# A change to a kernel

A Trainium2 kernel in raw Bass. Each change is traced through the code before it is run; then its result is given, and at the end why.

## The inputs

From the reference program:

~~~python
D_MODEL = 2048
BATCH = 1
SEQ = 256
DEPTH = 1
EPS = 1e-6
CONV_A_WIDTH = D_MODEL
CONV_A_K = 3
SSM_EXPAND = 2
SSM_D_INNER = SSM_EXPAND * D_MODEL
SSM_HEAD_DIM = 64
SSM_HEADS = SSM_D_INNER // SSM_HEAD_DIM
SSM_GROUPS = 8
SSM_STATE = 128
SSM_CONV_K = 4
SSM_CONV_DIM = SSM_D_INNER + 2 * SSM_GROUPS * SSM_STATE
SSM_CHUNK = 128
SSM_NORM_GROUP = SSM_D_INNER // SSM_GROUPS
D_FF = -(-(8 * D_MODEL) // (3 * 256)) * 256
OFF_GATE_A = 0
OFF_GATE_B = D_MODEL
OFF_A = 2 * D_MODEL
OFF_Z = OFF_A + 3 * CONV_A_WIDTH
OFF_XBC = OFF_Z + SSM_D_INNER
OFF_DT = OFF_XBC + SSM_CONV_DIM
IN_COLS = OFF_DT + SSM_HEADS
kernel_name = "hybrid_shortconv_ssd_gated_block"
_drawn_inputs = setup_inputs
def setup_inputs(seed: int = 0) -> dict:
    key = jax.random.key(seed)
    ks = jax.random.split(key, 20)
    L, D = DEPTH, D_MODEL
    f32 = jnp.float32
    def nrm(k, shape, fan_in):
        return jax.random.normal(k, shape, f32) * (fan_in ** -0.5)
    def gain(k, shape):
        return 1.0 + 0.02 * jax.random.normal(k, shape, f32)
    dt0 = jnp.exp(jax.random.uniform(ks[7], (L, SSM_HEADS), f32) * (np.log(0.1) - np.log(0.001)) + np.log(0.001))
    dt_bias = dt0 + jnp.log(-jnp.expm1(-dt0))
    a_log = jnp.log(jax.random.uniform(ks[8], (L, SSM_HEADS), f32, 1.0, 16.0))
    return {
        "x": jax.random.normal(ks[0], (BATCH, SEQ, D), f32),
        "norm_mix_g": gain(ks[1], (L, D)),
        "w_in": nrm(ks[2], (L, D, IN_COLS), D),
        "conv_a_w": nrm(ks[3], (L, CONV_A_K, CONV_A_WIDTH), CONV_A_K),
        "w_out_a": nrm(ks[4], (L, CONV_A_WIDTH, D), CONV_A_WIDTH),
        "ssm_conv_w": nrm(ks[5], (L, SSM_CONV_K, SSM_CONV_DIM), SSM_CONV_K),
        "ssm_conv_b": 0.02 * jax.random.normal(ks[6], (L, SSM_CONV_DIM), f32),
        "dt_bias": dt_bias,
        "a_log": a_log,
        "d_skip": gain(ks[9], (L, SSM_HEADS)),
        "ssm_norm_g": gain(ks[10], (L, SSM_D_INNER)),
        "w_out_ssm": nrm(ks[11], (L, SSM_D_INNER, D), SSM_D_INNER),
        "w_o": nrm(ks[12], (L, D, D), D),
        "norm_ffn_g": gain(ks[13], (L, D)),
        "w_ffn_gate": nrm(ks[14], (L, D, D_FF), D),
        "w_ffn_up": nrm(ks[15], (L, D, D_FF), D),
        "w_ffn_down": nrm(ks[16], (L, D_FF, D), D_FF),
        "norm_final_g": gain(ks[17], (D,)),
    }
def setup_inputs(seed=0):
    import zlib
    import numpy as np
    out = dict(_drawn_inputs(seed))
    spreads = {}
    factors = {'ssm_conv_b': 4.327,
     'd_skip': 7.763,
     'ssm_norm_g': 5.948,
     'norm_ffn_g': 4.508,
     'norm_final_g': 2.825}
    for name, (base, spread) in spreads.items():
        noise = np.random.default_rng([zlib.crc32(name.encode()), seed]).standard_normal(out[name].shape)
        drawn = base * np.exp(spread * noise) if base else spread * noise
        out[name] = __import__('jax').numpy.asarray(drawn.astype(out[name].dtype))
    for name, factor in factors.items():
        out[name] = (out[name] * factor).astype(out[name].dtype)
    return out
~~~

## The kernel

This version passes the check below. Parts that the changes do not touch are left out, as marked.

~~~python
import concourse.bass as bass
from concourse import mybir
from contextlib import ExitStack
import numpy as np
FP32 = mybir.dt.float32
FP32R = mybir.dt.float32r
ALU = mybir.AluOpType
ACT = mybir.ActivationFunctionType
P = 128
D_MODEL = 2048
SEQ = 256
EPS = 1e-6
D_INNER = 2 * D_MODEL
HEAD_DIM = 64
HEADS = D_INNER // HEAD_DIM
# ... lines 16 to 18 left out
CONV_DIM = D_INNER + 2 * GROUPS * STATE
CONV_K = 4
CONV_A_K = 3
D_FF = -(-(8 * D_MODEL) // (3 * 256)) * 256
# ... lines 23 to 26 left out
OFF_XBC = OFF_Z + D_INNER
OFF_DT = OFF_XBC + CONV_DIM
COLS = 512
TILES = COLS // P
KP = 2
SLOTS = 4
CHUNKS = SEQ // P
KD = D_MODEL // P
KF = D_FF // P
NP_D = KD // KP
NP_I = 2 * KD // KP
# ... lines 38 to 43 stand in the diff
PC_MIX_G = PC_CONV_B + CONV_TILES
PC_CONV_A = PC_MIX_G + KD
PC_SSM_G = PC_CONV_A + CONV_A_K * KD
PC_FFN_G = PC_SSM_G + 2 * KD
PC_ALL = PC_FFN_G + KD
PC_TABLES = -(-PC_ALL // P)
# ... lines 50 to 55 left out
N_F = N_O + BLK_D * NP_D
N_DN = N_F + BLK_F * 2 * NP_D
N_END = N_DN + BLK_D * NP_F
def hybrid_block_kernel(nc, x, norm_mix_g, w_in, conv_a_w, w_out_a, ssm_conv_w, ssm_conv_b, dt_bias,
# ... lines 60 to 62 left out
    with ctx:
# ... lines 64 to 72 left out
        Q, R, CO, W = 80, 168, 184, 189
        params = at("params", CO, [P, PC_ALL])
        ident = at("ident", CO + 1.5, [P, P])
        upto = at("upto", CO + 2, [P, P])
        after = at("after", CO + 2.5, [P, P], FP32R)
        after_f = at("after_f", CO + 3, [P, P])
        row_part = at("row_part", CO + 4.5, [P, CHUNKS, BLK_D])
        zero = at("zero", CO + 4.75, [P, 1])
        root = at("root", CO + 4.75 + 1 / 16, [P, 1])
        row_sum = at("row_sum", CO + 3.5, [P, CHUNKS])
        row_ms = at("row_ms", CO + 3.5 + 1 / 16, [P, CHUNKS])
        row_rms = at("row_rms", CO + 3.5 + 2 / 16, [P, CHUNKS])
        row_rstd = at("row_rstd", CO + 3.5 + 3 / 16, [P, CHUNKS])
# ... lines 86 to 91 left out
        par_rows = at("par_rows", Q + 32, [P, PC_TABLES, P])
        dtw_raw = at("dtw_raw", Q + 34, [P, KD, HEADS])
# ... lines 94 to 98 left out
        bias_b = at("bias_b", Q + 52, [P, HEADS])
        alog_b = at("alog_b", Q + 52.25, [P, HEADS])
# ... lines 101 to 105 left out
        S = Q + 64
# ... lines 107 to 120 left out
        skip_b = at("skip_b", S + 38.25, [P, HEADS])
# ... lines 122 to 137 left out
        h_tok = at("h_tok", R, [P, CHUNKS, D_MODEL])
        x_res = at("x_res", Q, [P, CHUNKS, D_MODEL])
        junk = at("junk", W + 8, [P, COLS])
        ff = at("ff", Q, [P, KF, 2, SEQ], FP32R)
        final_b = at("final_b", W + 10, [P, D_MODEL])
        y_out = at("y_out", 48, [P, CHUNKS, D_MODEL])
        ps = ctx.enter_context(nc.psum_tensor("ps", [P, 8, 512], FP32))
        def sem(name):
            return ctx.enter_context(nc.semaphore(name))
        weights_landed = [sem(f"weights_landed{s}") for s in range(SLOTS)]
        weights_hi, weights_split, weights_used = sem("weights_hi"), sem("weights_split"), sem("weights_used")
        x_landed = [sem(f"x_landed{c}") for c in range(CHUNKS)]
        x2_landed = sem("x2_landed")
        rows_landed, heads_landed, dtw_landed = sem("rows_landed"), sem("heads_landed"), sem("dtw_landed")
        final_landed, out_stored = sem("final_landed"), sem("out_stored")
        masks_set, masks_ready, after_ready, pads_zero = sem("masks_set"), sem("masks_ready"), sem("after_ready"), sem("pads_zero")
        params_t, params_ready = sem("params_t"), sem("params_ready")
        nrm_sum, nrm_ms, nrm_rms, nrm_rstd = sem("nrm_sum"), sem("nrm_ms"), sem("nrm_rms"), sem("nrm_rstd")
        nrm_scaled, nrm_t, nrm_hi, nrm_lo = sem("nrm_scaled"), sem("nrm_t"), sem("nrm_hi"), sem("nrm_lo")
        root_ready, zero_set = sem("root_ready"), sem("zero_set")
        dtw_hi_ok, dtw_ready, dt_sums, dt_half_kept, dt_cols_kept, dt_raw = (
            sem("dtw_hi_ok"), sem("dtw_ready"), sem("dt_sums"), sem("dt_half_kept"), sem("dt_cols_kept"), sem("dt_raw"))
        dt_step, dt_exp, heads_exp = sem("dt_step"), sem("dt_exp"), sem("heads_exp")
        cs_ready, decays_ready = sem("cs_ready"), sem("decays_ready")
        acc_copied = sem("acc_copied")
        conv_first, conv_taps, conv_act = sem("conv_first"), sem("conv_taps"), sem("conv_act")
        b_t, b_kept, c_kept, cb_ready, cb_kept = sem("b_t"), sem("b_kept"), sem("c_kept"), sem("cb_ready"), sem("cb_kept")
        now_kept = sem("now_kept")
        z_kept, x_t, xprep = sem("z_kept"), sem("x_t"), sem("xprep")
        seg_in, seg_ready, seg_exp, mix_ready = sem("seg_in"), sem("seg_ready"), sem("seg_exp"), sem("mix_ready")
        y_first, y_second, state_kept, y_sum = sem("y_first"), sem("y_second"), sem("state_kept"), sem("y_sum")
        g_sq, g_ms, g_rms, g_scaled = sem("g_sq"), sem("g_ms"), sem("g_rms"), sem("g_scaled")
        yz_t, yz_hi, yz_lo = sem("yz_t"), sem("yz_hi"), sem("yz_lo")
        g_rstd = sem("g_rstd")
        gate_done, mb_done = sem("gate_done"), sem("mb_done")
        ac_kept, ch_done, a_first, a_taps = sem("ac_kept"), sem("ch_done"), sem("a_first"), sem("a_taps")
        ch_t, a_pre_kept, b_tok_kept, a_b_t = sem("ch_t"), sem("a_pre_kept"), sem("b_tok_kept"), sem("a_b_t")
        a_done, a_hi, a_lo = sem("a_done"), sem("a_hi"), sem("a_lo")
        val_part, val_done, val_t, out_hi, out_lo = (
            sem("val_part"), sem("val_done"), sem("val_t"), sem("out_hi"), sem("out_lo"))
# ... lines 178 to 183 stand in the diff
            return ps[:, b:b + 2, :].rearrange("p b (m t) -> p (b m) t", t=SEQ)
        def per_head(ap):
            return ap.unsqueeze(2).to_broadcast([P, HEADS_G, HEAD_DIM])
        def heads_of(ap):
# ... lines 188 to 194 left out
        parameter_loads, at_row = [], 0
        for r in rows:
            done = 0
            while done < r.shape[0]:
                n = min(r.shape[0] - done, P - at_row % P)
                parameter_loads.append((par_rows[at_row % P:at_row % P + n, at_row // P, :], r[done:done + n, :]))
# ... lines 201 to 203 left out
        def _(sp):
            def load(n, c, w, row0, col):
                s = c % SLOTS
                sp.dma_start(raw[s][:, :, :],
                             w[row0:row0 + KP * P, bass.ds(col, COLS)].rearrange("(k p) n -> p k n", p=P))\
# ... lines 209 to 222 stand in the diff
                           OFF_XBC + D_INNER + GROUPS * STATE + i * COLS)
            with sp.Fori(0, GROUPS) as g:
                load_block(N_G + g * (2 * NP_D), w_in[0], NP_D, OFF_XBC + g * COLS)
                load_block(N_G + g * (2 * NP_D) + NP_D, w_in[0], NP_D, OFF_Z + g * COLS)
            with sp.Fori(1, BLK_D + 1) as i:
                n = (N_OS - (NP_D + NP_I)) + i * (NP_D + NP_I)
                load_block(n, w_in[0], NP_D, (OFF_GATE_B - COLS) + i * COLS)
# ... lines 230 to 237 left out
            sp.wait_ge(weights_used, N_O)
            for c in range(CHUNKS):
                sp.dma_start(x_res[:, c, :], x_v[:, c, :]).then_inc(x2_landed, 16)
            sp.dma_start(final_b[:, :], norm_final_g.partition_broadcast(P)).then_inc(final_landed, 16)
            with sp.Fori(1, BLK_D) as i:
                load_block(N_O + i * NP_D, w_o[0], NP_D, i * COLS)
            with sp.Fori(0, BLK_F) as i:
                load_block(N_F + i * (2 * NP_D), w_ffn_gate[0], NP_D, i * COLS)
                load_block(N_F + i * (2 * NP_D) + NP_D, w_ffn_up[0], NP_D, i * COLS)
            with sp.Fori(0, BLK_D // 2) as i:
                for c in range(2 * NP_F):
                    sp.wait_ge(weights_split, N_DN + i * (2 * NP_F) + c - (SLOTS - 1))
# ... lines 250 to 256 stand in the diff
        def _(pool):
            nc.gpsimd.memset(zero[:, :], 0.0).then_inc(zero_set, 1)
            nc.gpsimd.memset(ident[:, :], 0.0).then_inc(masks_set, 1)
# ... lines 260 to 263 left out
            nc.gpsimd.affine_select(out=ident[:, :], in_=ident[:, :], compare_op=ALU.not_equal, fill=1.0,
# ... lines 265 to 267 left out
            nc.gpsimd.affine_select(out=after_f[:, :], in_=after_f[:, :], compare_op=ALU.is_gt, fill=0.0,
                                    base=0, pattern=[[-1, P]], channel_multiplier=1).then_inc(masks_ready, 1)
            pool.wait_ge(weights_used, N_A)
# ... lines 271 to 280 stand in the diff
                if not (isinstance(n, int) and n < SLOTS):
                    act.wait_ge(weights_used, n - (SLOTS - 1))
                nc.scalar.activation(w_hi[s][:, :, :], raw[s][:, :, :], ACT.Copy).then_inc(weights_hi, 1)
            def stream(n0, pieces, steps):
                for c in range(pieces):
                    hi(n0 + c, c)
                    for f in steps.get(c, []):
                        f()
            def both(a, b):
                return {k: a.get(k, []) + b.get(k, []) for k in sorted(set(a) | set(b))}
            act.wait_ge(zero_set, 1)
            nc.scalar.activation(root[:, :], zero[:, :], ACT.Sqrt).then_inc(root_ready, 1)
            for c in range(CHUNKS):
# ... lines 294 to 313 stand in the diff
                act.wait_ge(heads_landed, 48)
                nc.scalar.activation(anow_b[:, :], alog_b[:, :], ACT.Exp).then_inc(heads_exp, 1)
            def keep_dt_half():
                act.wait_ge(dt_sums, 1)
                nc.scalar.activation(dt_half[:, :], ps[0:HEADS, 7, SEQ:2 * SEQ], ACT.Copy).then_inc(dt_half_kept, 1)
# ... lines 319 to 321 left out
            def decays():
                act.wait_ge(cs_ready, 1)
                nc.scalar.activation(dec_end[:, :], ps[:, 7, 0:HEADS], ACT.Exp).then_inc(decays_ready, 1)
                nc.scalar.activation(dec_in[:, :], ps[:, 7, HEADS:2 * HEADS], ACT.Exp).then_inc(decays_ready, 1)
# ... lines 326 to 335 left out
            def conv_first_tap(q, tile):
                def f():
# ... lines 338 to 342 left out
                    for m in range(TILES):
                        nc.scalar.activation(
                            x_conv[:, m, :], x_pre[:, m, CONV_K - 1:CONV_K - 1 + SEQ], ACT.Identity,
                            scale=params[:, bass.ds(tile + (PC_CONV_W + (CONV_K - 1) * CONV_TILES + m), 1)],
                            bias=params[:, bass.ds(tile + (PC_CONV_B + m), 1)]).then_inc(conv_first, 1)
                return f
            def conv_silu(q, dst):
                def f():
# ... lines 351 to 353 left out
                    nc.scalar.activation(dst[:, :, :], x_conv[:, :, :], ACT.Silu).then_inc(conv_act, 1)
                return f
            def keep_b(i):
                def f():
                    act.wait_ge(b_t, i + 1)
                    nc.scalar.activation(b_first[:, TILES * i:TILES * (i + 1), :].rearrange("p g n -> p (g n)"),
                                         ps[:, 6, :], ACT.Copy).then_inc(b_kept, 1)
                return f
            def keep_c(i):
                def f():
                    act.wait_ge(conv_act, 2 * i + 2)
                    nc.scalar.activation(c_last[:, TILES * i:TILES * (i + 1), :], c_feat[:, :, P:2 * P],
                                         ACT.Copy).then_inc(c_kept, 1)
# ... lines 367 to 373 left out
            for i in range(2):
                n = N_BC + 2 * i * NP_D
                steps = {9: [copy_block(2 * i, n + NP_D, 0)],
# ... lines 377 to 383 stand in the diff
                stream(n, 2 * NP_D, steps)
            def now(g):
                def f():
# ... lines 387 to 390 left out
                    nc.scalar.activation(b_now[:, :], b_first[:, bass.ds(g, 1), :].rearrange("p a n -> p (a n)"),
                                         ACT.Copy).then_inc(now_kept, 1)
                    nc.scalar.activation(c_now[:, :], c_last[:, bass.ds(g, 1), :].rearrange("p a n -> p (a n)"),
                                         ACT.Copy).then_inc(now_kept, 1)
# ... lines 395 to 410 left out
            def keep_state(g):
                def f():
# ... lines 413 to 415 left out
                    nc.scalar.activation(state_sb[:, :], ps[:, 6, :], ACT.Copy).then_inc(state_kept, 1)
                return f
            def group_squares(g):
                def f():
                    for c in range(CHUNKS):
                        act.wait_ge(y_sum, 6 * g + 6)
                        nc.scalar.activation(z_act[:, c, :], y[:, c, :], ACT.Square,
                                             accum_out=grp_sum[:, c:c + 1]).then_inc(g_sq, 1)
# ... lines 424 to 484 left out
            def a_first_tap(i, first):
                def f():
# ... lines 487 to 496 left out
                    for m in range(TILES):
                        nc.scalar.activation(
                            a_conv[:, m, :], a_pre[:, m, CONV_A_K - 1:CONV_A_K - 1 + SEQ], ACT.Copy,
                            scale=params[:, bass.ds(TILES * i + (PC_CONV_A + (CONV_A_K - 1) * KD + m), 1)])\
# ... lines 501 to 529 left out
            def h_squares(c):
                def f():
                    for t in range(CHUNKS):
                        act.wait_ge(h_sum, 2 * c + t + 1)
                        if not (isinstance(c, int) and c == 0 and t == 0):
                            act.wait_ge(h_sq, 2 * c + t)
                        nc.scalar.activation(junk[:, :], h_tok[:, t, bass.ds(c * COLS, COLS)], ACT.Square,
                                             accum_out=row_part[:, t, bass.ds(c, 1)]).then_inc(h_sq, 1)
                return f
            def keep_h_hi(c):
                def f():
                    for m in range(TILES):
                        act.wait_ge(h_t, 2 * c + m // 2 + 1)
                        nc.scalar.activation(
                            normed[:, bass.ds(TILES * c + m, 1), 0, :].rearrange("p a t -> p (a t)"),
                            ps[:, 6 + m // 2, (m % 2) * SEQ:(m % 2 + 1) * SEQ], ACT.Copy,
                            scale=params[:, bass.ds(TILES * c + (PC_FFN_G + m), 1)]).then_inc(h_hi, 1)
# ... lines 547 to 552 left out
            def h_root():
                act.wait_ge(h_ms, 1)
                nc.scalar.activation(row_rms[:, :], row_ms[:, :], ACT.Sqrt).then_inc(h_rms, 1)
            def f_own(i, first=False):
                n = N_F + i * (2 * NP_D)
                freed = (BLK_D, val_part) if first else (i + BLK_D, val_done)
                return {10: [gate(ACT.Silu, n + NP_D, *freed, scale=row_rstd)]}
            stream(N_F, 2 * NP_D, both(both(o_last(BLK_D - 1), {8: [h_root]}), f_own(0, True)))
            with act.Fori(0, BLK_F - 1) as i:
                stream((N_F + 2 * NP_D) + i * (2 * NP_D), 2 * NP_D,
                       both({5: [keep_hi(ff, i, i + BLK_D)]}, f_own(i + 1)))
# ... lines 564 to 585 stand in the diff
                s = c % SLOTS
                dve.wait_ge(weights_hi, n + 1)
                nc.vector.tensor_tensor(w_lo[s][:, :, :], raw[s][:, :, :], w_hi[s][:, :, :].bitcast(FP32),
                                        ALU.subtract).then_inc(weights_split, 1)
            def stream(n0, pieces, steps):
                for c in range(pieces):
                    lo(n0 + c, c)
                    for f in steps.get(c, []):
                        f()
            def both(a, b):
                return {k: a.get(k, []) + b.get(k, []) for k in sorted(set(a) | set(b))}
            dve.wait_ge(masks_ready, 3)
            nc.vector.tensor_copy(after[:, :], after_f[:, :]).then_inc(after_ready, 1)
            for c in range(CHUNKS):
# ... lines 600 to 613 stand in the diff
                    dve.wait_ge(nrm_hi, 2 * b + 2)
                    for j in range(2):
                        t = 2 * b + j
                        nc.vector.scalar_tensor_tensor(
                            out=normed[:, t, 1, :], in0=ps[:, b, j * SEQ:(j + 1) * SEQ],
# ... lines 619 to 626 stand in the diff
                                        ALU.subtract).then_inc(dtw_ready, 1)
            def keep_dt_cols():
                dve.wait_ge(dt_half_kept, 1)
                nc.vector.tensor_tensor(dt_cols[:, :], ps[0:HEADS, 7, 0:SEQ], dt_half[:, :], ALU.add)\
# ... lines 631 to 641 left out
            def dt_argument():
                dve.wait_ge(dt_raw, 1)
                dve.wait_ge(heads_landed, 48)
# ... lines 645 to 670 left out
            def conv_tap(q, tile, j):
                def f():
                    before = 12 * q + 4 * (CONV_K - 2 - j)
                    for m in range(TILES):
# ... lines 675 to 678 left out
                        nc.vector.scalar_tensor_tensor(
                            out=x_conv[:, m, :], in0=x_pre[:, m, j:j + SEQ],
                            scalar=params[:, bass.ds(tile + (PC_CONV_W + j * CONV_TILES + m), 1)],
                            in1=x_conv[:, m, :], op0=ALU.mult, op1=ALU.add).then_inc(conv_taps, 1)
                return f
            def keep_cb(i):
                def f():
                    dve.wait_ge(cb_ready, i + 1)
                    for c in range(CHUNKS):
                        nc.vector.tensor_tensor(cb[:, TILES * i:TILES * (i + 1), c, :],
                                                ps[:, 6 + c, :].rearrange("p (g l) -> p g l", l=P),
                                                upto[:, :].unsqueeze(1).to_broadcast([P, TILES, P]), ALU.mult)\
# ... lines 691 to 693 left out
            def conv_steps(q, tile, s):
                return {s: [conv_tap(q, tile, 2)], s + 1: [conv_tap(q, tile, 1)], s + 2: [conv_tap(q, tile, 0)]}
            def c_steps(i):
                return both(conv_steps(2 * i + 1, C_TILE + TILES * i, 2), {9: [keep_cb(i)]})
# ... lines 698 to 704 stand in the diff
                stream(N_BC + 2 * i * NP_D, 2 * NP_D, steps)
            def seg_input(g, b):
                c, h = b // 2, HEADS_G * g + 4 * (b % 2)
                def f():
# ... lines 709 to 718 left out
            def seg_mix(g, b):
                def f():
                    dve.wait_ge(seg_exp, 4 * g + b + 1)
                    nc.vector.tensor_tensor(
                        mix[:, b, :, :], mix[:, b, :, :],
                        cb[:, bass.ds(g, 1), b // 2, :].to_broadcast([P, 4, P]), ALU.mult).then_inc(mix_ready, 1)
# ... lines 725 to 860 left out
            def oa_value(i, first):
                def f():
# ... lines 863 to 869 left out
                    nc.vector.tensor_tensor(val[:, :, :], val[:, :, :], merged_b[:, :, bass.ds(COLS * i, COLS)],
                                            ALU.add).then_inc(val_done, 1)
# ... lines 872 to 878 left out
            def sum_h(c):
                def f():
                    dve.wait_ge(weights_used, N_O + NP_D + c * NP_D)
                    dve.wait_ge(x2_landed, 16 * CHUNKS)
                    bank = 2 * (c % 2) if isinstance(c, int) else None
                    for t in range(CHUNKS):
                        nc.vector.tensor_tensor(h_tok[:, t, bass.ds(c * COLS, COLS)], ps[:, bank + t, :],
                                                x_res[:, t, bass.ds(c * COLS, COLS)], ALU.add).then_inc(h_sum, 1)
                return f
            def keep_h_lo(c):
                def f():
                    for m in range(TILES):
                        dve.wait_ge(h_hi, 4 * c + 2 * (m // 2) + 2)
                        nc.vector.scalar_tensor_tensor(
                            out=normed[:, TILES * c + m, 1, :],
                            in0=ps[:, 6 + m // 2, (m % 2) * SEQ:(m % 2 + 1) * SEQ],
                            scalar=params[:, PC_FFN_G + TILES * c + m:PC_FFN_G + TILES * c + m + 1],
                            in1=normed[:, TILES * c + m, 0, :].bitcast(FP32),
                            op0=ALU.mult, op1=ALU.subtract).then_inc(h_lo, 1)
                return f
            def o_last(c):
                return {2: [sum_h(c)], 5: [keep_h_lo(c)]}
# ... lines 901 to 915 stand in the diff
                    dve.wait_ge(gate_done, i + (2 * BLK_D + 1))
                    dve.wait_ge(val_t, i + BLK_D)
                    for t in range(CHUNKS):
                        ins = nc.vector.scalar_tensor_tensor(
                            out=val[:, t, :], in0=ps[:, 2 + t, :], scalar=row_rstd[:, t:t + 1],
                            in1=gate_val[:, t, :], op0=ALU.mult, op1=ALU.mult)
                    ins.then_inc(val_done, 1)
                return f
            def f_last(i):
                return {2: [f_value(i)], 5: [keep_lo(ff, i, i + BLK_D)]}
            stream(N_F, 2 * NP_D, both(o_last(BLK_D - 1), {7: [lambda: mean_square(h_sq, 2 * BLK_D, 0)],
                                                           8: [lambda: reciprocal_root(0)]}))
            with dve.Fori(0, BLK_F - 1) as i:
                stream((N_F + 2 * NP_D) + i * (2 * NP_D), 2 * NP_D, f_last(i))
            def sum_down(c):
# ... lines 931 to 957 stand in the diff
                def f():
                    s = c % SLOTS
                    for m in range(TILES):
                        out_m = ps[:, bank + m // 2, (m % 2) * SEQ:(m % 2 + 1) * SEQ]
                        for kk in range(KP):
                            k = c * KP + kk - k0
                            hi_w = w_hi[s][:, kk, m * P:(m + 1) * P]
                            lo_w = w_lo[s][:, kk, m * P:(m + 1) * P]
                            nc.tensor.matmul(out_m, hi_w, src[:, k, 0, :], start=(k == 0 and m % 2 == 0), stop=False,
                                             skip_group_check=True)
                            nc.tensor.matmul(out_m, hi_w, src[:, k, 1, :], start=False, stop=False,
                                             skip_group_check=True)
                            last = nc.tensor.matmul(out_m, lo_w, src[:, k, 0, :], start=False, stop=(k == k_all - 1),
# ... lines 971 to 980 stand in the diff
                            hi_a = src[:, k, 0, t * P:(t + 1) * P]
                            lo_a = src[:, k, 1, t * P:(t + 1) * P]
                            nc.tensor.matmul(out_t, hi_a, w_hi[s][:, kk, :], start=(k == 0), stop=False)
                            nc.tensor.matmul(out_t, hi_a, w_lo[s][:, kk, :], start=False, stop=False)
                            last = nc.tensor.matmul(out_t, lo_a, w_hi[s][:, kk, :], start=False, stop=(k == k_all - 1))
                    return last
                return f
            def stream(n0, products, steps):
                for c, multiply in enumerate(products):
                    for f in steps.get(c, []):
                        f()
                    pe.wait_ge(weights_split, n0 + c + 1)
                    multiply().then_inc(weights_used, 1)
            def both(a, b):
                return {k: a.get(k, []) + b.get(k, []) for k in sorted(set(a) | set(b))}
            def feature_block(src, bank, pieces, c0=0):
                return [features(src, c0 * KP, bank, c0 + c, pieces * KP) for c in range(pieces)]
            def token_block(src, bank, pieces, c0=0):
                return [(lambda c=c: tokens(src, c * KP, bank, c0 + c, pieces * KP)()) for c in range(pieces)]
# ... lines 1000 to 1010 stand in the diff
                    pe.wait_ge(params_ready, 1)
                for b in range(KD // 2 if c else KD // 2 - 1):
                    for j in range(2):
                        for cc in ([c] if b < 7 else range(CHUNKS)):
                            t = 2 * b + j
                            last = nc.tensor.transpose(ps[:, b, j * SEQ + cc * P:j * SEQ + (cc + 1) * P],
# ... lines 1017 to 1022 stand in the diff
                    nc.tensor.matmul(ps[0:HEADS, 7, :], dtw_hi[:, k, :], normed[:, k, :, :].rearrange("p a t -> p (a t)"),
                                     start=(k == 0), stop=False)
                    last = nc.tensor.matmul(ps[0:HEADS, 7, 0:SEQ], dtw_lo[:, k, :], normed[:, k, 0, :],
                                            start=False, stop=(k == KD - 1))
                last.then_inc(dt_sums, 1)
            def transpose_dt():
                pe.wait_ge(dt_cols_kept, 1)
                for c in range(CHUNKS):
                    last = nc.tensor.transpose(ps[:, 6, c * HEADS:(c + 1) * HEADS], dt_cols[:, c * P:(c + 1) * P],
                                               ident[0:HEADS, 0:HEADS])
                last.then_inc(dt_raw, 1)
# ... lines 1034 to 1038 left out
            def transpose_b(i):
                def f():
                    pe.wait_ge(conv_act, 2 * i + 1)
                    pe.wait_ge(*((cb_kept, 2) if i else (dt_step, 1)))
                    for m in range(TILES):
                        last = nc.tensor.transpose(ps[:, 6, m * P:(m + 1) * P], b_feat[:, m, 0:P], ident[:, :])
                    last.then_inc(b_t, 1)
                return f
            def multiply_cb(i):
                def f():
# ... lines 1049 to 1051 left out
                    for c in range(CHUNKS):
                        for m in range(TILES):
                            last = nc.tensor.matmul(ps[:, 6 + c, m * P:(m + 1) * P], b_feat[:, m, c * P:(c + 1) * P],
                                                    c_feat[:, m, c * P:(c + 1) * P], start=True, stop=True)
                    last.then_inc(cb_ready, 1)
                return f
# ... lines 1058 to 1064 stand in the diff
                stream(N_BC + 2 * i * NP_D,
                       feature_block(normed, 0, NP_D) + feature_block(normed, 4, NP_D, NP_D), steps)
            def segment(g, b):
                def f():
# ... lines 1069 to 1078 left out
            def transpose_x(g):
                def f():
# ... lines 1081 to 1085 left out
                    for c in range(CHUNKS):
                        for m in range(TILES):
                            last = nc.tensor.transpose(ps[:, 6 + c, m * P:(m + 1) * P],
                                                       x_conv[:, m, c * P:(c + 1) * P], ident[:, :])
                        last.then_inc(x_t, 1)
                return f
            def own_products(c):
                for h in range(HEADS_G):
                    last = nc.tensor.matmul(ps[:, 7, h * HEAD_DIM:(h + 1) * HEAD_DIM], mix[:, 2 * c + h // 4, h % 4, :],
# ... lines 1095 to 1112 left out
            def transpose_yz(g):
                def f():
                    pe.wait_ge(g_scaled, 2 * g + 2)
                    for b in range(2):
                        for j in range(2):
                            for c in range(CHUNKS):
                                m = 2 * b + j
                                last = nc.tensor.transpose(ps[:, 6 + b, j * SEQ + c * P:j * SEQ + (c + 1) * P],
# ... lines 1121 to 1123 left out
            def own_steps(g):
                steps = {3 + 3 * b: [segment(g, b)] for b in range(4)}
# ... lines 1126 to 1133 left out
            def transpose_value(v, src, bank, ready, first, freed, done, steps_free=1):
                def f():
# ... lines 1136 to 1138 left out
                    for m in range(TILES):
                        for c in range(CHUNKS):
                            last = nc.tensor.transpose(
# ... lines 1142 to 1178 left out
            stream(N_OA + 2 * NP_D, oa_products, {0: [wait(gate_done, BLK_D + 1)],
                                                  3: [wait(b_tok_kept, BLK_D), transpose_out(0, True)],
                                                  8: [wait(val_part, 1)]})
            with pe.Fori(0, BLK_D - 2) as i:
                stream((N_OA + 4 * NP_D) + i * (2 * NP_D), oa_products,
                       {0: [wait(gate_done, i + (BLK_D + 2))], 3: [transpose_out(i + 1)], 8: [wait(val_part, i + 2)]})
            def transpose_h(c):
                def f():
# ... lines 1187 to 1189 left out
                    for b in range(2):
                        for j in range(2):
                            for t in range(CHUNKS):
                                col = c * COLS + (2 * b + j) * P
                                last = nc.tensor.transpose(ps[:, 6 + b, j * SEQ + t * P:j * SEQ + (t + 1) * P],
                                                           h_tok[:, t, col:col + P], ident[:, :])
                        last.then_inc(h_t, 1)
                return f
            for c in range(BLK_D):
                steps = ({0: [wait(gate_done, 2 * BLK_D)], 3: [transpose_out(BLK_D - 1)], 6: [wait(out_lo, BLK_D)]},
                         {0: [wait(val_part, BLK_D)], 3: [transpose_h(0)]},
                         {3: [transpose_h(1)]},
                         {0: [wait(h_sum, 4)], 3: [transpose_h(2)]})[c]
                stream(N_O + c * NP_D, token_block(merged, 2 * (c % 2), NP_D), steps)
            f_products = token_block(normed, 0, NP_D) + token_block(normed, 2, NP_D, NP_D)
            stream(N_F, f_products, {0: [wait(h_sum, 6), wait(h_lo, 12)], 3: [transpose_h(3)], 6: [wait(h_lo, 16)]})
            with pe.Fori(0, BLK_F - 1) as i:
                stream((N_F + 2 * NP_D) + i * (2 * NP_D), f_products,
                       {0: [wait(gate_done, i + (2 * BLK_D + 1))], 3: [transpose_out(i + BLK_D)],
                        8: [wait(val_done, i + (BLK_D + 1))]})
            n_val = BLK_D + BLK_F
            for i in range(BLK_D // 2):
                products = token_block(ff, 0, NP_F) + token_block(ff, 2, NP_F, NP_F)
                if i == 0:
                    steps = {0: [wait(gate_done, BLK_D + n_val)], 3: [transpose_out(n_val - 1)],
# ... lines 1215 to 1221 stand in the diff
def kernel(**inputs):
    import numpy as _np
    import concourse.bacc as _bacc
    from concourse import mybir as _mybir
# ... lines 1226 to 1238 left out
~~~

## The check

Each version is built for the chip and then run in the instruction-level simulator with its race detector on. The run must end, and the outputs must be finite and agree with the reference within bounds. A version can fail by a data race, a semaphore race, a deadlock, NaN or inf, wrong values, a read of memory that it has not written, or a refusal by the build. The simulator fills memory that was never written with NaN and refuses most reads of bytes that still belong to an earlier tile. The race detector takes semaphore waits and drains, with what follows from them, as order. Queue order serves between TensorE's matmuls and transposes, except in the row-tile case below; on another engine it does not order a compute instruction's write after an earlier compute instruction's read, whatever the distance. It also counts as data races, when nothing orders them, two engines on one PSUM bank and 32-partition quadrant, reads included; two matmuls from different row tiles of one tiling mode into one bank and quadrant; and two Pool instructions in which different Q7 cores both read or both write the same 16 partitions, the cores being counted from each operand's start partition. A wait on an engine's compute instruction covers its earlier compute instructions. Most reads of SBUF or PSUM bytes last written under another tensor's name are refused, padding included.

## Change 1, to the kernel above

~~~diff
--- before.py
+++ after.py
@@ -38,6 +38,7 @@
 NP_F = KF // KP
 BLK_D = D_MODEL // COLS
 BLK_F = D_FF // COLS
+DVE_COLS = 5 * D_MODEL // 8
 CONV_TILES = CONV_DIM // P
 PC_CONV_W = 0
 PC_CONV_B = PC_CONV_W + CONV_K * CONV_TILES
@@ -178,6 +179,7 @@
         h_sum, h_sq, h_t, h_hi, h_lo = sem("h_sum"), sem("h_sq"), sem("h_t"), sem("h_hi"), sem("h_lo")
         h_part, h_ms, h_rms, h_rstd = sem("h_part"), sem("h_ms"), sem("h_rms"), sem("h_rstd")
         d_summed, d_sq, d_gained = sem("d_summed"), sem("d_sq"), sem("d_gained")
+        d_last = sem("d_last")
         fin_ready = [sem(f"fin_ready{c}") for c in range(CHUNKS)]
         block = ctx.enter_context(nc.Block())
         def blk2(b):
@@ -209,14 +211,21 @@
                   .then_inc(weights_landed[s], 16)
             def load_block(n0, w, pieces, col, row_first=0, first=False):
                 for c in range(pieces):
+                    if first and c == SLOTS:
+                        load_dt()
                     if not (first and c < SLOTS):
                         sp.wait_ge(weights_split, n0 + c - (SLOTS - 1))
                     load(n0 + c, c, w, (row_first + c) * KP * P, col)
             x_v = x[0].rearrange("(c p) d -> p c d", p=P)
             for c in range(CHUNKS):
                 sp.dma_start(x_tok[:, c, :], x_v[:, c, :]).then_inc(x_landed[c], 16)
-            sp.dma_start(dtw_raw[:, :, :], w_in[0][:, OFF_DT:OFF_DT + HEADS].rearrange("(k p) n -> p k n", p=P))\
-              .then_inc(dtw_landed, 16)
+            for dst, src in parameter_loads:
+                sp.dma_start(dst, src).then_inc(rows_landed, 16)
+            def load_dt():
+                sp.dma_start(dtw_raw[:, :, :], w_in[0][:, OFF_DT:OFF_DT + HEADS].rearrange("(k p) n -> p k n", p=P))\
+                  .then_inc(dtw_landed, 16)
+                for dst, src in ((bias_b, dt_bias), (alog_b, a_log), (skip_b, d_skip)):
+                    sp.dma_start(dst[:, :], src[0].partition_broadcast(P)).then_inc(heads_landed, 16)
             for i in range(2):
                 load_block(N_BC + 2 * i * NP_D, w_in[0], NP_D, OFF_XBC + D_INNER + i * COLS, first=(i == 0))
                 load_block(N_BC + (2 * i + 1) * NP_D, w_in[0], NP_D,
@@ -250,7 +259,7 @@
                     load(None, c, w_ffn_down[0], (c % NP_F) * KP * P, (2 * i + c // NP_F) * COLS)
             out_v = out[0].rearrange("(c p) d -> p c d", p=P)
             for c in range(CHUNKS):
-                sp.wait_ge(fin_ready[c], 1)
+                sp.wait_ge(fin_ready[c], 2)
                 sp.dma_start(out_v[:, c, :], y_out[:, c, :]).then_inc(out_stored, 16)
             sp.wait_ge(out_stored, 16 * CHUNKS)
         @block.gpsimd
@@ -271,10 +280,6 @@
             nc.gpsimd.memset(a_pre[:, :, 0:CONV_A_K - 1], 0.0).then_inc(pads_zero, 1)
         @block.scalar
         def _(act):
-            for dst, src in parameter_loads:
-                act.dma_start(dst, src).then_inc(rows_landed, 16)
-            for dst, src in ((bias_b, dt_bias), (alog_b, a_log), (skip_b, d_skip)):
-                act.dma_start(dst[:, :], src[0].partition_broadcast(P)).then_inc(heads_landed, 16)
             def hi(n, c):
                 s = c % SLOTS
                 act.wait_ge(weights_landed[s], (n - s) * (16 // SLOTS) + 16)
@@ -294,20 +299,17 @@
                 act.wait_ge(x_landed[c], 16)
                 nc.scalar.activation(x_nrm[:, c, :], x_tok[:, c, :], ACT.Square, accum_out=row_sum[:, c:c + 1])\
                     .then_inc(nrm_sum, 1)
-            for c in range(CHUNKS):
                 act.wait_ge(nrm_ms, c + 1)
                 nc.scalar.activation(row_rms[:, c:c + 1], row_ms[:, c:c + 1], ACT.Sqrt).then_inc(nrm_rms, 1)
-            act.wait_ge(params_ready, 1)
             def norm_hi(b):
                 def f():
+                    act.wait_ge(params_ready, 1)
                     act.wait_ge(nrm_t, b + 1)
                     for j in range(2):
                         t = 2 * b + j
                         nc.scalar.activation(normed[:, t, 0, :], ps[:, b, j * SEQ:(j + 1) * SEQ], ACT.Copy,
                                              scale=params[:, PC_MIX_G + t:PC_MIX_G + t + 1]).then_inc(nrm_hi, 1)
                 return f
-            norm_hi(0)()
-            norm_hi(1)()
             def dt_weights():
                 act.wait_ge(dtw_landed, 16)
                 nc.scalar.activation(dtw_hi[:, :, :], dtw_raw[:, :, :], ACT.Copy).then_inc(dtw_hi_ok, 1)
@@ -377,7 +379,7 @@
                          10: [conv_first_tap(2 * i, B_TILE + TILES * i)],
                          13: [conv_silu(2 * i, b_feat)]}
                 if i == 0:
-                    steps |= {c: [norm_hi(c + 2)] for c in range(6)}
+                    steps |= {c: [norm_hi(0), norm_hi(1)] if c == 0 else [norm_hi(c + 1)] for c in range(7)}
                     steps = both(steps, {6: [dt_weights], 10: [keep_dt_half], 14: [dt_exponential]})
                 else:
                     steps = both(steps, both(c_steps(0), {3: [decays]}))
@@ -564,22 +566,26 @@
             def d_squares(c):
                 def f():
                     for t in range(CHUNKS):
-                        act.wait_ge(d_summed, 2 * c + t + 1)
-                        act.wait_ge(h_sq, 2 * BLK_D)
-                        if c or t:
-                            act.wait_ge(d_sq, 2 * c + t)
-                        nc.scalar.activation(junk[:, :], h_tok[:, t, c * COLS:(c + 1) * COLS], ACT.Square,
-                                             accum_out=row_part[:, t, c:c + 1]).then_inc(d_sq, 1)
-                return f
+                        square_h(c, t)
+                return f
+            def square_h(c, t):
+                act.wait_ge(d_summed, 2 * c + t + 1)
+                act.wait_ge(h_sq, 2 * BLK_D)
+                if c or t:
+                    act.wait_ge(d_sq, 2 * c + t)
+                nc.scalar.activation(junk[:, :], h_tok[:, t, c * COLS:(c + 1) * COLS], ACT.Square,
+                                     accum_out=row_part[:, t, c:c + 1]).then_inc(d_sq, 1)
             stream(N_DN, 2 * NP_F, {5: [keep_hi(ff, BLK_F - 1, BLK_D + BLK_F - 1)], NP_F + 3: [d_squares(0)]})
             stream(N_DN + 2 * NP_F, 2 * NP_F, {3: [d_squares(1)], NP_F + 3: [d_squares(2)]})
             nc.scalar.activation(root[:, :], zero[:, :], ACT.Sqrt)
-            d_squares(3)()
-            act.wait_ge(h_ms, 2)
-            nc.scalar.activation(row_rms[:, :], row_ms[:, :], ACT.Sqrt).then_inc(h_rms, 1)
-            act.wait_ge(h_rstd, 2)
-            act.wait_ge(d_gained, 2 * BLK_D)
-            nc.scalar.activation(y_out[:, 1, :], y_out[:, 1, :], ACT.Copy, scale=row_rstd[:, 1:2]).then_inc(fin_ready[1], 1)
+            for t in range(CHUNKS):
+                square_h(BLK_D - 1, t)
+                act.wait_ge(h_ms, t + 2)
+                nc.scalar.activation(row_rms[:, t:t + 1], row_ms[:, t:t + 1], ACT.Sqrt).then_inc(h_rms, 1)
+                act.wait_ge(h_rstd, t + 2)
+                act.wait_ge(d_gained, 2 * (BLK_D - 1) + t + 1)
+                nc.scalar.activation(y_out[:, t, DVE_COLS:], y_out[:, t, DVE_COLS:], ACT.Copy, scale=row_rstd[:, t:t + 1])\
+                    .then_inc(fin_ready[t], 1)
         @block.vector
         def _(dve):
             def lo(n, c):
@@ -600,14 +606,14 @@
                 dve.wait_ge(nrm_sum, c + 1)
                 nc.vector.tensor_scalar(row_ms[:, c:c + 1], row_sum[:, c:c + 1], 1.0 / D_MODEL, EPS, ALU.mult, ALU.add)\
                     .then_inc(nrm_ms, 1)
-            for c in range(CHUNKS):
                 dve.wait_ge(nrm_rms, c + 1)
                 nc.vector.reciprocal(row_rstd[:, c:c + 1], row_rms[:, c:c + 1]).then_inc(nrm_rstd, 1)
                 dve.wait_ge(nrm_rstd, c + 1)
                 nc.vector.tensor_scalar(x_nrm[:, c, :], x_tok[:, c, :], row_rstd[:, c:c + 1], None, ALU.mult)\
                     .then_inc(nrm_scaled, 1)
-            dve.wait_ge(params_t, 1)
-            nc.vector.tensor_copy(params[:, :], ps[:, 7, 0:PC_ALL]).then_inc(params_ready, 1)
+                if c == 0:
+                    dve.wait_ge(params_t, 1)
+                    nc.vector.tensor_copy(params[:, :], ps[:, 7, 0:PC_ALL]).then_inc(params_ready, 1)
             dve.wait_ge(params_ready, 1)
             def norm_lo(b):
                 def f():
@@ -619,8 +625,6 @@
                             scalar=params[:, PC_MIX_G + t:PC_MIX_G + t + 1], in1=normed[:, t, 0, :].bitcast(FP32),
                             op0=ALU.mult, op1=ALU.subtract).then_inc(nrm_lo, 1)
                 return f
-            norm_lo(0)()
-            norm_lo(1)()
             def dt_weights():
                 dve.wait_ge(dtw_hi_ok, 1)
                 nc.vector.tensor_tensor(dtw_lo[:, :, :], dtw_raw[:, :, :], dtw_hi[:, :, :].bitcast(FP32),
@@ -698,7 +702,8 @@
             for i in range(2):
                 steps = conv_steps(2 * i, B_TILE + TILES * i, 10)
                 if i == 0:
-                    steps = both(steps, {c: [norm_lo(c + 2)] for c in range(6)})
+                    steps = both(steps, {c: [norm_lo(0), norm_lo(1)] if c == 0 else [norm_lo(c + 1)]
+                                         for c in range(7)})
                     steps = both(steps, {6: [dt_weights], 10: [keep_dt_cols], 13: [dt_argument], 15: [dt_rest]})
                 else:
                     steps = both(steps, c_steps(0))
@@ -901,15 +906,16 @@
             stream(N_O, NP_D, oa_last(BLK_D - 1))
             for c in range(BLK_D - 1):
                 stream(N_O + (c + 1) * NP_D, NP_D, o_last(c))
-            def mean_square(sq, n_sq, k):
+            def mean_square(sq, n_sq, k, t0=0, t1=CHUNKS):
                 dve.wait_ge(sq, n_sq)
-                nc.vector.reduce_sum(row_sum[:, :], row_part[:, :, :], axis=mybir.AxisListType.X).then_inc(h_part, 1)
+                nc.vector.reduce_sum(row_sum[:, t0:t1], row_part[:, t0:t1, :], axis=mybir.AxisListType.X)\
+                    .then_inc(h_part, 1)
                 dve.wait_ge(h_part, k + 1)
-                nc.vector.tensor_scalar(row_ms[:, :], row_sum[:, :], 1.0 / D_MODEL, EPS, ALU.mult, ALU.add)\
+                nc.vector.tensor_scalar(row_ms[:, t0:t1], row_sum[:, t0:t1], 1.0 / D_MODEL, EPS, ALU.mult, ALU.add)\
                     .then_inc(h_ms, 1)
-            def reciprocal_root(k):
+            def reciprocal_root(k, t0=0, t1=CHUNKS):
                 dve.wait_ge(h_rms, k + 1)
-                nc.vector.reciprocal(row_rstd[:, :], row_rms[:, :]).then_inc(h_rstd, 1)
+                nc.vector.reciprocal(row_rstd[:, t0:t1], row_rms[:, t0:t1]).then_inc(h_rstd, 1)
             def f_value(i):
                 def f():
                     dve.wait_ge(weights_used, N_F + 2 * NP_D + i * (2 * NP_D))
@@ -931,27 +937,34 @@
                 def f():
                     dve.wait_ge(weights_used, N_DN + (c + 1) * NP_F)
                     for t in range(CHUNKS):
-                        part = h_tok[:, t, c * COLS:(c + 1) * COLS]
-                        nc.vector.tensor_tensor(part, part, ps[:, 2 * (c % 2) + t, :], ALU.add).then_inc(d_summed, 1)
-                return f
+                        add_down(c, t)
+                return f
+            def add_down(c, t):
+                part = h_tok[:, t, c * COLS:(c + 1) * COLS]
+                nc.vector.tensor_tensor(part, part, ps[:, 2 * (c % 2) + t, :], ALU.add).then_inc(d_summed, 1)
             def gain_h(c):
                 def f():
                     dve.wait_ge(final_landed, 16)
                     for t in range(CHUNKS):
-                        dve.wait_ge(d_summed, 2 * c + t + 1)
-                        nc.vector.tensor_tensor(y_out[:, t, c * COLS:(c + 1) * COLS], h_tok[:, t, c * COLS:(c + 1) * COLS],
-                                                final_b[:, c * COLS:(c + 1) * COLS], ALU.mult).then_inc(d_gained, 1)
-                return f
+                        apply_gain(c, t)
+                return f
+            def apply_gain(c, t):
+                dve.wait_ge(d_summed, 2 * c + t + 1)
+                nc.vector.tensor_tensor(y_out[:, t, c * COLS:(c + 1) * COLS], h_tok[:, t, c * COLS:(c + 1) * COLS],
+                                        final_b[:, c * COLS:(c + 1) * COLS], ALU.mult).then_inc(d_gained, 1)
             stream(N_DN, 2 * NP_F, both(f_last(BLK_F - 1), {NP_F + 2: [sum_down(0)], NP_F + 4: [gain_h(0)]}))
             stream(N_DN + 2 * NP_F, 2 * NP_F, {2: [sum_down(1)], 4: [gain_h(1)],
                                                NP_F + 2: [sum_down(2)], NP_F + 4: [gain_h(2)]})
-            sum_down(3)()
-            gain_h(3)()
-            mean_square(d_sq, 2 * BLK_D, 1)
-            reciprocal_root(1)
-            dve.wait_ge(h_rstd, 2)
-            nc.vector.tensor_scalar(y_out[:, 0, :], y_out[:, 0, :], row_rstd[:, 0:1], None, ALU.mult)\
-                .then_inc(fin_ready[0], 1)
+            for t in range(CHUNKS):
+                dve.wait_ge(d_last, t + 1)
+                add_down(BLK_D - 1, t)
+                apply_gain(BLK_D - 1, t)
+                mean_square(d_sq, 2 * (BLK_D - 1) + t + 1, t + 1, t, t + 1)
+                reciprocal_root(t + 1, t, t + 1)
+                dve.wait_ge(h_rstd, t + 2)
+                dve.wait_ge(d_gained, 2 * (BLK_D - 1) + t + 1)
+                nc.vector.tensor_scalar(y_out[:, t, 0:DVE_COLS], y_out[:, t, 0:DVE_COLS], row_rstd[:, t:t + 1], None,
+                                        ALU.mult).then_inc(fin_ready[t], 1)
         @block.tensor
         def _(pe):
             def features(src, k0, bank, c, k_all):
@@ -971,10 +984,10 @@
                                                     skip_group_check=True)
                     return last
                 return f
-            def tokens(src, k0, bank, c, k_all):
+            def tokens(src, k0, bank, c, k_all, tiles=range(CHUNKS)):
                 def f():
                     s = c % SLOTS
-                    for t in range(CHUNKS):
+                    for t in tiles:
                         out_t = ps[:, bank + t, :]
                         for kk in range(KP):
                             k = k0 + kk
@@ -1000,11 +1013,6 @@
             def wait(s, v):
                 return lambda: pe.wait_ge(s, v)
             pe.wait_ge(masks_ready, 3)
-            pe.wait_ge(rows_landed, 16 * len(parameter_loads))
-            for j in range(PC_TABLES):
-                n = min(P, PC_ALL - j * P)
-                last = nc.tensor.transpose(ps[:, 7, j * P:j * P + n], par_rows[0:n, j, :], ident[0:n, 0:n])
-            last.then_inc(params_t, 1)
             for c in range(CHUNKS):
                 pe.wait_ge(nrm_scaled, c + 1)
                 if c == CHUNKS - 1:
@@ -1017,6 +1025,12 @@
                                                        x_nrm[:, cc, t * P:(t + 1) * P], ident[:, :])
                     if c == CHUNKS - 1:
                         last.then_inc(nrm_t, 1)
+                if c == 0:
+                    pe.wait_ge(rows_landed, 16 * len(parameter_loads))
+                    for j in range(PC_TABLES):
+                        n = min(P, PC_ALL - j * P)
+                        last = nc.tensor.transpose(ps[:, 7, j * P:j * P + n], par_rows[0:n, j, :], ident[0:n, 0:n])
+                    last.then_inc(params_t, 1)
             def project_dt():
                 pe.wait_ge(dtw_ready, 1)
                 for k in range(KD):
@@ -1058,7 +1072,7 @@
             for i in range(2):
                 steps = {15: [transpose_b(i)]}
                 if i == 0:
-                    steps |= {c: [wait(nrm_lo, max(4, 2 * c + 2))] for c in range(8)}
+                    steps |= {c: [wait(nrm_lo, 2 * c + 2)] for c in range(8)}
                     steps |= {8: [project_dt], 11: [transpose_dt]}
                 else:
                     steps |= {0: [wait(acc_copied, 1)], 1: [running_sums], 7: [multiply_cb(0)], 8: [wait(acc_copied, 2)]}
@@ -1215,7 +1229,13 @@
                              NP_F - 2: [wait(out_lo, n_val)]}
                 else:
                     steps = {0: [wait(d_summed, 2)], NP_F: [wait(d_summed, 4)]}
-                stream(N_DN + i * 2 * NP_F, products, steps)
+                tail = 0 if i == 0 else SLOTS
+                stream(N_DN + i * 2 * NP_F, products[:2 * NP_F - tail], steps)
+            for t in range(CHUNKS):
+                for c in range(2 * NP_F - SLOTS, 2 * NP_F):
+                    pe.wait_ge(weights_split, N_END - 2 * NP_F + c + 1)
+                    last = tokens(ff, (c - NP_F) * KP, 2, c, KF, tiles=[t])()
+                last.then_inc(d_last, 1)
 _INS = ["x", "norm_mix_g", "w_in", "conv_a_w", "w_out_a", "ssm_conv_w", "ssm_conv_b", "dt_bias", "a_log", "d_skip",
         "ssm_norm_g", "w_out_ssm", "w_o", "norm_ffn_g", "w_ffn_gate", "w_ffn_up", "w_ffn_down", "norm_final_g"]
 _OUTS = [((1, SEQ, D_MODEL), "float32")]
~~~

### Trace

1. The hunks, in order.
 - A new constant `DVE_COLS` = 5·2048/8 = 1280 and a new semaphore `d_last`.
 - SP queue: `parameter_loads` move here from ACT. `load_dt` brings `dtw_raw`, `bias_b`, `alog_b` and `skip_b` at piece 4 of the first block. The output store waits `fin_ready[c]` for 2.
 - ACT head: DMAs removed, the norm loops merged, `norm_hi(0)` and `norm_hi(1)` moved into the stream at step 0, and the others moved to step b-1.
 - ACT tail: `square_h` per row chunk, and scaling of `y_out[:, t, 1280:]`.
 - DVE head: merged loop, with the `params` copy inside c = 0 and `norm_lo` moved as on ACT.
 - DVE tail: `mean_square` and `reciprocal_root` take column ranges, and work on the last block goes per t.
 - PE: `tokens` gets `tiles`, the parameter transposes to bank 7 follow the c = 0 transposes, the `nrm_lo` wait loses its floor of 4, and the last four products leave the stream and raise `d_last`.

2. SP queue. Do the landed counts still hold? `rows_landed` gets one increment of 16 per parameter load and PE waits `16 * len(parameter_loads)`. `heads_landed` gets 3·16 = 48, which is what its readers wait for. `load_dt` runs at c = 4, before the wait `weights_split >= 1`. Pieces 0 to 3 need no split, and ACT asks for `dtw_landed` only after its piece 6. Pieces 4 to 6 need splits 1 to 3, from earlier pieces. Each wait asks for the full total on its own semaphore, as the Trainium skill's DMA page requires. No cycle appears here.

3. Norm head. Can the merged loops block each other? For c = 0, ACT squares and raises `nrm_sum` to 1. DVE writes `row_ms` and raises `nrm_ms`, ACT takes the root, and DVE inverts and scales, giving `nrm_scaled` = 1. PE then transposes chunk 0 into banks 0 to 6 (`KD // 2 - 1` = 7) and the parameter rows into bank 7, columns 0 to 351, and raises `params_t`. DVE copies `params`, then starts c = 1, for which ACT needs nothing from PE. PE on c = 1 waits `nrm_scaled` 2 and `params_ready` 1 before writing bank 7. This closes: bank 7 is read before it is rewritten, and nothing waits in a circle.

4. ACT and DVE norm steps. The ACT step list is {0: b = 0, 1; 1: b = 2; ...; 6: b = 7}, which is eight calls, and DVE matches it. `norm_hi(b)` waits `nrm_t >= b + 1` and raises `nrm_hi` by 2. `norm_lo(b)` waits `nrm_hi >= 2 * b + 2`, reads `ps[:, b, ...]` and raises `nrm_lo` by 2. ACT's stream does `hi(0)` before `norm_hi(0)`. DVE's does `lo(0)` before `norm_lo(0)`. So `weights_split` reaches 1 before any norm step on DVE.

5. PE wait on `nrm_lo`. The old line was `max(4, 2 * c + 2)`, and the new line is `2 * c + 2`. As for the operands, product c reads `normed` tiles 2c and 2c+1, which `norm_lo(c)` completes at count 2c+2, so the reads are covered. Are the output banks free too? `feature_block(normed, 0, NP_D)` calls `features(src, 0, bank=0, ...)`, whose output is `ps[:, bank + m // 2, ...]` for m = 0 to 3: bank 0 for m = 0, 1 and bank 1 for m = 2, 3. Every product, c = 0 included, writes both banks.

6. First trip of that stream. PE does its steps for c = 0, `wait(nrm_lo, 2)`, then `weights_split >= n0 + 1`, then multiplies. `nrm_lo` = 2 says that `norm_lo(0)` is complete, so bank 0 has been read by ACT (`nrm_hi` 2) and DVE. Bank 1 holds the transposes of tiles 2 and 3. Its readers are ACT `norm_hi(1)`, raising `nrm_hi` to 3 and 4, and DVE `norm_lo(1)`, raising `nrm_lo` to 3 and 4. Neither is implied by `nrm_lo >= 2`.

7. Does the split wait imply them? `weights_split` = 1 comes from `lo(0)`, which precedes both norm steps in DVE's stream. `lo(1)` would come after `norm_lo(1)`, but product 0 does not wait for it. `weights_hi` 1 likewise precedes `norm_hi(1)`. No other wait sits in between: the step dictionary for i = 0 has only the `nrm_lo` wait at key 0. So the m = 2 matmul, with `start=(k == 0 and m % 2 == 0)`, may overwrite bank 1 while DVE is still reading it for `norm_lo(1)`, and possibly while ACT reads it for `norm_hi(1)`. The old floor of 4 ordered exactly these.

8. Is this met in practice as well as in principle? After `norm_lo(0)`, DVE goes directly to `norm_lo(1)`, two reads of 256 columns in bank 1, while PE starts product 0 with 12 matmuls into bank 0 and then enters bank 1. The streams are close together, and the detector needs only the missing order. The Trainium skill's PSUM page says a TensorE write and a VectorE or ScalarE access to one bank and quadrant collide, and the hardware does not arbitrate. For c = 1 the wait is 4, which covers bank 1, but product 0 has already written there.

9. Down-projection tail. NP_F = 22, so a pair has 44 products. Pieces 40 to 43 leave the stream, and `weights_used` ends at N_END - 4. ACT's last `hi` waits n - 3 = N_END - 4, which is met. The four slots stay intact through both t passes. Tail k runs over 36 to 43, so `start` stays false and the accumulation in banks 2 and 3 continues. `d_last` 1 releases bank 2 while PE works in bank 3. No collision follows.

10. Final chain. For t = 0, 1: `d_summed` 7, 8; `d_sq` 7, 8; `h_part`, `h_ms`, `h_rms` and `h_rstd` 2, 3. All match `k + 1` with k = t + 1. Both engines wait `d_gained` 7 + t and scale disjoint columns, and `fin_ready[t]` reaches 2 before its store. The reduction operands are [P, 1, 4] to [P, 1] in SBUF, legal on the Vector engine. This part closes.

11. Weighing. The queue moves, the head merge and the new tail hold. The one fault is bank 1: product 0's writes have no order after `norm_hi(1)` and `norm_lo(1)`. The missing order exists on every schedule, while damaged values depend on timing, so the forecast is a data race on PSUM bank 1 at the start of the first stream.

Verdict before the run: it fails with a data race (chance of passing: 3 in 100).

### Result

The version failed with a data race.

~~~text
PsumBankConflict: PSUM bank conflict (core 0): PE WRITE(ps) and the earlier Activation READ(ps) both use PSUM bank 1, partitions 0-31, and nothing orders them: the earlier instruction is Activation instruction #10 and engine PE is only synchronized with Activation instructions through #8.
Prior Instruction I-1498 : ACT Activation out=[dt.float32r@normed_61_set+1536:[[8192, 128], [1, 256]]] in=[dt.float32@ps_set+768:[[4096, 128], [1, 256]], 0, dt.float32@params_62_set+243:[[352, 128], [1, 1]], 0] func=ActivationFunctionType.Copy  update:S[nrm_hi]++1
Current Instruction I-5530 :  PE Matmult out=[dt.float32@ps_set+512:[[4096, 128], [1, 256]]] in=[dt.float32r@normed_61_set:[[8192, 128], [1, 256]], dt.float32r@weights_hi0_53_set+256:[[1024, 128], [1, 128]]] start_tensor_calc=True stop_tensor_calc=False tile_size=(128, 128) tile_position=(0, 0) 
~~~

## Trying a fix

Steps 5 to 7 found this fault. Activation #10 reads `ps` from 768 in bank 1, the second read of `norm_hi(1)`; #8 ends `norm_hi(0)`. The PE write at 512 is `m` = 2 of product 0. The repair must make product 0 wait for `nrm_lo` 4.

~~~diff
--- before.py
+++ after.py
@@ -1073,5 +1073,5 @@
                 steps = {15: [transpose_b(i)]}
                 if i == 0:
-                    steps |= {c: [wait(nrm_lo, 2 * c + 2)] for c in range(8)}
+                    steps |= {c: [wait(nrm_lo, max(4, 2 * c + 2))] for c in range(8)}
                     steps |= {8: [project_dt], 11: [transpose_dt]}
                 else:
~~~

`nrm_lo` 4 means `norm_lo(1)` is complete, and it waited for `nrm_hi` 4, so both engines have left banks 0 and 1 before any product. Both norm calls stand at step 0 and need no product, so no cycle forms. Banks 4, 5 and 7 are rewritten only after `nrm_lo` 16. The remaining risk is a second fault in the moved loads or the new tail, where the recounted semaphore values and banks close. Chance of passing: 91 in 100.

The patched version passed the check.

The pass, in the simulator alone and not on a chip, confirms that the floor orders both readers of bank 1. It cures the fault and gives up the overlap of product 0's bank 0 matmuls with `norm_lo(1)`. "must make product 0 wait for `nrm_lo` 4" is too strong: with both norm calls before the DVE stream, `weights_split` would give the order. "Banks 4, 5 and 7 are rewritten only after `nrm_lo` 16" misses chunk 1's transposes into bank 7, after `params_ready`.

## Why change 1 failed

The rule comes from the stated check: two engines on one bank and quadrant need an order. In the kernel before the change the same floor stood there, and the first two norm calls also preceded the streams.

The Trainium skill's PSUM page says such accesses, made at the same time, are not arbitrated, mostly give wrong reads and raise PSUM_COLLISION. The matmul can also overwrite transposes not yet read. A chip is exposed to harm if the accesses overlap or reverse; not run.

The trace in hindsight. The forecast before the first run was right, and for the right cause; steps 5 to 7 decided it. The message confirms the ACT reader that step 7 called possible. It does not show the DVE reader, which the same missing wait leaves unordered. The pass of the patched version, which differs from the failing one only in this wait, settles for the simulator the doubts closed in steps 2, 3, 9 and 10: queue moves, merged head, `d_last` tail and final scaling.

To carry over. When steps that read PSUM banks move from before a matmul stream into it, check for each product, the first above all, every bank it writes, not only the operand tiles it reads, against what its semaphore waits cover, with what follows from them.
